# A change to a kernel

A Trainium2 kernel in raw Bass. Each change is traced through the code before it is run; then its result is given, and at the end why.

## The inputs

From the reference program:

~~~python
D_MODEL = 1024
BATCH = 1
SEQ = 256
DEPTH = 2
HEAD_DIM = 64
BLOCK = 128
A_HEADS = 8
A_KV_HEADS = 2
WINDOW = 128
B_HEADS = 8
FOX_BIAS_INIT = 3.0
C_HEADS = 8
IDX_HEADS = 4
IDX_DIM = 64
DSA_TOPK_MAX = 256
D_HEADS = 8
MLA_Q_RANK = 256
MLA_KV_RANK = 128
MLA_NOPE = 64
MLA_ROPE = 32
MLA_V = 64
ROPE_THETA = 10000.0
N_EXPERTS = 16
N_GROUPS = 4
EXPERTS_PER_GROUP = N_EXPERTS // N_GROUPS
TOPK_GROUPS = 1
TOPK_EXPERTS = 2
D_FF_EXPERT = 512
LN_EPS = 1e-5
RMS_EPS = 1e-6
ALPHA = (2 * DEPTH) ** 0.25
BETA = (8 * DEPTH) ** -0.25
N_EVEN = (DEPTH + 1) // 2
N_ODD = DEPTH // 2
MIX_WIDTH = A_HEADS * HEAD_DIM + B_HEADS * HEAD_DIM
EVEN_SIZES = (A_HEADS * HEAD_DIM, A_KV_HEADS * HEAD_DIM, A_KV_HEADS * HEAD_DIM,
              B_HEADS * HEAD_DIM, B_HEADS * HEAD_DIM, B_HEADS * HEAD_DIM, B_HEADS)
EVEN_VALUE_SLOTS = (2, 5)
ODD_VALUE_SLOTS = (2,)
N_SUB = 3
HALF_STEP = 0.5
D_FF = 2816
CONV_WIDTH = 4
EPS = 1e-6
LRU_WIDTH = D_MODEL
LRU_HEADS = 8
LRU_C = 8.0
def setup_inputs(seed=0):
    out = dict(first_inputs(seed))
    for name, value in second_inputs(seed + 1).items():
        if name != "x":
            out[name + "_2"] = value
    return out
def setup_inputs(seed=0):
    import zlib
    import numpy as np
    out = dict(_drawn_inputs(seed))
    spreads = {}
    factors = {'even_b_f': 40.008,
     'even_sinks': 2.713,
     'odd_q_norm': 8.0,
     'odd_kv_norm': 8.0,
     'lru_ba_2': 8.0,
     'lru_bx_2': 8.0,
     'ssd_conv_b_2': 3.327,
     'ssd_d_2': 3.231,
     'mlstm_conv_b_2': 2.97,
     'mlstm_norm_g_2': 2.886,
     'mlstm_skip_2': 4.309}
    for name, (base, spread) in spreads.items():
        noise = np.random.default_rng([zlib.crc32(name.encode()), seed]).standard_normal(out[name].shape)
        drawn = base * np.exp(spread * noise) if base else spread * noise
        out[name] = jnp.asarray(drawn.astype(out[name].dtype))
    for name, factor in factors.items():
        out[name] = (out[name] * factor).astype(out[name].dtype)
    return out
~~~

## The kernel

This version passes the check below. Parts that the changes do not touch are left out, as marked.

~~~python
from contextlib import ExitStack
import numpy as np
import concourse.bass as bass
from concourse import mybir
ALU = mybir.AluOpType
ACT = mybir.ActivationFunctionType
F32 = mybir.dt.float32
F32R = mybir.dt.float32r
AX = mybir.AxisListType
P = 128
T = 256
TT = T // P
D = 1024
KD = D // P
HD = 64
# ... lines 16 to 20 left out
CH = FG // P
NE, DFE = 16, 512
DFF = 2816
MOE_G = 2 * NE
FFN_G = DFF // FG
# ... lines 26 to 37 stand in the diff
    return [m for m, x in enumerate(MOD_POINTS) if x == (i, at)]
# ... lines 39 to 58 left out
C_ID, C_NEGW, C_NEGC, C_CAUS, C_TRIT, C_BD, C_COS, C_SIN, C_TIE, NCONST = np.cumsum(
# ... lines 60 to 64 left out
        self.name, self.kind, self.n, self.u, self.cb, self.ub, self.v2, self.me = name, kind, n, u, cb, ub, v2, me
        self.layer = self.i = self.sub = self.items = self.hs = self.sb = 0
        self.end, self.ln, self.scaled_by_pool = n, 0, False
        self.wb = self.we = self.pb = self.forget_used = 0
        self.pieces, self.used, self.n_proj, self.before = [], [], 0, None
class Head:
    def __init__(self, kind, h, scale, at, q, k, v):
        self.kind, self.h, self.scale, self.at, self.q, self.k, self.v = kind, h, scale, at, q, k, v
GROUPS = {"even": [("window", 0), ("window", 2), ("window", 4), ("window", 6),
# ... lines 74 to 81 left out
    for kind, first in GROUPS[name]:
# ... lines 83 to 135 left out
    items, plan = [], []
    def project(r, w, spans=None):
        src = w.rearrange("(k p) n -> p k n", p=P)
        for lo, hi in spans or [(lo, min(lo + PW, w.shape[1])) for lo in range(0, w.shape[1], PW)]:
# ... lines 140 to 142 left out
        r.n_proj = len(r.pieces)
# ... lines 144 to 191 left out
        r.ln = norms
        if r.kind in ("even", "moe", "odd"):
# ... lines 194 to 196 left out
    for r, after in zip(work, work[1:]):
        after.before = r
    for r, after in zip(plan, plan[1:]):
        r.scaled_by_pool = r.kind in ("even", "moe", "odd") and after.kind in ("even", "moe", "odd")
    return items, plan, v2
def program(nc, a, out):
    items, plan, v2_end = make_plan(a)
    with ExitStack() as ctx:
        sems = {}
        def S(name):
            if name not in sems:
                sems[name] = ctx.enter_context(nc.semaphore(name))
            return sems[name]
# ... lines 210 to 212 left out
        X = sb("X", [P, TT, D])
        XN = sb("XN", [P, TT, D])
        XT = sb("XT", [P, KD, T])
        ROWB = sb("ROWB", [P, 2, D])
        CON = sb("CON", [P, NCONST])
        COL = sb("COL", [P, ROW_TILES * P])
        MOD = sb("MOD", [P, 2, 72])
# ... lines 220 to 222 left out
        RW = sb("RW", [P, KD, NE])
        WF = sb("WF", [P, KD, 8])
        RB = sb("RB", [P, NE])
        SINK = sb("SINK", [P, 8])
        SSDD = sb("SSDD", [P, 8])
        MARKS = sb("MARKS", [1, 128])
        BF = sb("BF", [16, 8])
        WQKV = sb("WQKV", [P, 3, 16, 4])
        WGT = sb("WGT", [P, 4, 2, 8, 4])
        ST = sb("ST", [P, 192])
        NAR = 16192
        WGH, WGL = (sb(n, [P, 2, 2 * KD * P], F32R) for n in ("WGH", "WGL"))
        XTB = sb("XTB", [P, 2, KD, T], F32R)
        XTH, XTL = XTB[:, 0, :, :], XTB[:, 1, :, :]
        with nc.sbuf_tensor("AR", [P, NAR], F32) as AR:
            pass
        WDH, WDL = (sb(n, [P, 2, D], F32R) for n in ("WDH", "WDL"))
        W3H, W3L = (sb(n, [P, PIECE], F32R) for n in ("W3H", "W3L"))
        HTH, HTL = (sb(n, [P, 2, 512], F32R) for n in ("HTH", "HTL"))
# ... lines 242 to 246 left out
        PS = ctx.enter_context(nc.psum_tensor("PS", [P, 8, 512], F32))
        PSY = PS[:, 0:4, :].rearrange("p (t h) n -> p t (h n)", t=TT)
# ... lines 249 to 264 left out
            def c(self, ins):
                self.n += 1
                ins.then_inc(S(self.name), 1)
                self.e.wait_ge(S(self.name), self.n)
# ... lines 269 to 279 left out
        SPW = carve(A1 + 2 * T, 6, T)
# ... lines 281 to 300 left out
        XNF = XN[:, :, :].rearrange("p t d -> p (t d)")
# ... lines 302 to 330 left out
        GA = carve(0, 8, T)
# ... lines 332 to 346 left out
        ACD = carve(11784 + 4096, 64)
        H2_RS = carve(11784 + 2048, 2, T)
        G4 = XNF[:, 0:1536].rearrange("p (k c e) -> p k c e", c=4, e=8)
        K4 = XNF[:, 1536:1792].rearrange("p (k i c) -> p k i c", i=4, c=4)
# ... lines 351 to 361 left out
        SPX = [XN[0:4, 1, i * T:(i + 1) * T] for i in range(4)] + [EM[0:4, 0:T], PM[0:4, 0:T]]
# ... lines 363 to 384 left out
        BLK = [(0, P), (P, MW)]
# ... lines 386 to 392 stand in the diff
                roots += [(r.name, 0), (r.name, 1)]
# ... lines 394 to 401 stand in the diff
        HYB_TILES = [k for lo, hi in HYB_SPANS for k in range(lo // P, -(-hi // P))]
        TILE_OF = {r.name: [(p, j) for p in range(r.n_proj) for j in range(-(-r.pieces[p][3] // P))]
# ... lines 404 to 411 left out
        for n, it in enumerate(items):
# ... lines 413 to 415 left out
            LANDS.append(in_slot[n % SLOTS])
# ... lines 417 to 422 stand in the diff
            if k == KD:
# ... lines 424 to 426 left out
            hi, lo = (W[:, b, 0:k * w].rearrange("p (k w) -> p k w", k=k) for W in (WGH, WGL))
# ... lines 428 to 465 left out
        def _(sp):
# ... lines 467 to 520 left out
            for r in plan:
# ... lines 522 to 525 left out
                else:
# ... lines 527 to 536 stand in the diff
                pool.dma_start(dst, src, allow_slow_non_contiguous=True).then_inc(S(name), 16)
# ... lines 538 to 540 left out
            ld(BF[0:16, 2:3], a["ssd_a_log_2"].rearrange("a h -> h a"), "small_load")
# ... lines 542 to 561 stand in the diff
                src = a[name].rearrange(f"{' '.join(names)} -> ({' '.join(names)})").rearrange("(r c) -> r c", c=P)
                done = 0
                while done < n:
                    t, q = divmod(at + done, P)
                    m = min(n - done, P - q)
# ... lines 567 to 573 stand in the diff
            gmul(K4, K4, bc(WQKV[:, 0, :, :].unsqueeze(2), (P, 16, 4, 4)), ALU.mult).then_inc(S("fold"), 1)
            pool.wait_ge(S("fold"), 2)
            gmul(G4[:, :, 0:2, :], G4[:, :, 0:2, :], G4[:, :, 2:4, :], ALU.add).then_inc(S("fold"), 1)
# ... lines 577 to 587 left out
            for n, r in enumerate(plan):
# ... lines 589 to 641 left out
# ... lines 642 to 648 stand in the diff
# ... lines 649 to 664 left out
        def _(pe):
            mm = nc.tensor.matmul
            def columns():
                pe.wait_ge(S("con_load"), 16)
                pe.wait_ge(S("rows_load"), 16 * N_ROWS[0])
                for t in range(ROW_TILES):
                    m = min(P, NROWS - t * P)
                    nc.tensor.transpose(PS[:, 4 + t, 0:m], ROWS_IN[0:m, t * P:(t + 1) * P], ID[0:m, 0:m])\
                      .then_inc(S("cols_ps"), 1)
# ... lines 674 to 687 left out
            def out_piece(r, p, k0, split):
# ... lines 689 to 710 stand in the diff
                    pe.wait_ge(S("piece_lo"), r.pb + p + 1)
                    _, hi, lo = piece(r, p)
# ... lines 713 to 800 left out
            def forget_gates(r):
# ... lines 802 to 805 left out
                ins.then_inc(S("w_used"), 1)
            def even(r):
# ... lines 808 to 815 stand in the diff
# ... lines 816 to 863 left out
            def hidden_layer(r, beside):
                turn = MOD_TURNS.get(r.name)
                def gate_up(j):
# ... lines 867 to 870 left out
                    for m in range(2):
                        for k in range(KD):
# ... lines 873 to 875 left out
                            for q, (w_, x_) in enumerate(((WGH, XTH), (WGH, XTL), (WGL, XTH))):
# ... lines 877 to 907 stand in the diff
                    pe.wait_ge(S("mod_out"), turn)
# ... lines 909 to 914 stand in the diff
# ... lines 915 to 917 left out
            def moe(r):
                base, units, picks = N_PIECE * r.me, N_UNIT * r.me, (NE - DENSE) * r.me
                turn = MOD_TURNS[r.name]
# ... lines 921 to 1086 left out
                def slot_read(i):
                    if i == 2:
# ... lines 1089 to 1095 stand in the diff
                                 start=k == 0, stop=k == KD - 1)
# ... lines 1097 to 1139 left out
                scattered(NE - 2)
# ... lines 1141 to 1146 stand in the diff
            def mod(r):
# ... lines 1148 to 1330 left out
        BN = ST[:, 0:24].rearrange("p (t h s) -> p t h s", t=TT, h=2)
        MV = ST[:, 24:28].rearrange("p (t s) -> p t s", t=TT)
        EPSC, SD, RSTD, SSQ = ST[:, 28:30], ST[:, 30:32], ST[:, 32:34], ST[:, 34:36]
# ... lines 1334 to 1346 left out
        ENM = ST[:, 152:160].rearrange("p (t h) -> p t h", t=TT)
# ... lines 1348 to 1353 stand in the diff
            L = Lane(act, "act")
            c = L.c
            count = {"var": 0, "xres": 0, "sp": 0, "tile": 0, "ssq": 0}
            f = nc.scalar.activation
            def root_of_variance(eps):
# ... lines 1359 to 1364 stand in the diff
                    count["xres"] += 1
# ... lines 1366 to 1373 stand in the diff
                f(e, a_, ACT.Exp, scale=-1.0).then_inc(S("sp_e"), 1)
            def trn_out(r, u, mod=False, norm=False):
                for k in range(KD):
                    act.wait_ge(S("xt_ps"), 4 * u + k // 2 + 1)
                    src = PS[:, 4 + k // 2, (k % 2) * T:(k % 2 + 1) * T]
                    if mod:
                        i = r.layer * 3 + r.sub
                        f(XT[:, k, :], src, ACT.Identity, scale=MODA[:, i, k:k + 1],
                          bias=MOD[:, r.layer, r.sub * 24 + k:r.sub * 24 + k + 1]).then_inc(S("xt"), 1)
                    elif norm and r is not plan[0]:
                        n = {"moe0": 0, "odd": 1, "moe1": 2}[r.name] * KD + k
                        f(XT[:, k, :], src, ACT.Identity, scale=col("ln_g", n), bias=col("ln_b", n))\
                            .then_inc(S("xt"), 1)
                    else:
# ... lines 1388 to 1395 stand in the diff
                n = r.pieces[p][0]
                act.wait_ge(S(f"w_land{n % SLOTS}"), LANDS[n])
                if p >= 2:
                    act.wait_ge(S("w_used"), r.used[p - 2])
# ... lines 1400 to 1406 stand in the diff
                if r.kind == "moe":
                    expert_high(r, 0)
                    expert_high(r, 1)
                elif r.items:
                    split_high(r, 0, True)
                else:
                    high(r, 0)
                    high(r, 1)
# ... lines 1415 to 1468 left out
                              accum_out=SM[:, b, t:t + 1]).then_inc(S("p"), 1)
# ... lines 1470 to 1477 stand in the diff
                      PS[:, 4 * (i % 2):4 * (i % 2) + 4, :].rearrange("p (t h) n -> p t (h n)", t=TT)[:, :, 0:PW],
                      ACT.Copy).then_inc(S("tm_even"), 1)
# ... lines 1480 to 1490 stand in the diff
                    for p in range(3 * i, 3 * i + 3):
                        high(r, p + 2)
                    act.wait_ge(S("w_used"), r.used[3 * i + 2])
# ... lines 1494 to 1515 left out
                f(DKV.rearrange("p t h d -> p t (h d)"),
                  PS[:, 0:4, :].rearrange("p (t h) n -> p t (h n)", t=TT), ACT.Copy).then_inc(S("dqkv"), 1)
                attention(r, units_of("odd"))
                trn_out(r, r.u + 1)
# ... lines 1520 to 1526 stand in the diff
                q = TURN * MOD_TURNS[r.name] + m
                turn, k = q // TURN, q % TURN
                if q >= 2:
                    act.wait_ge(S("mod_acc"), q - 1)
                src = a["ada_w_2"][turn // 9, k * P:(k + 1) * P, AW * (turn % 9):AW * (turn % 9 + 1)]
                act.dma_start(ADW[:, q % 2, :], src).then_inc(S(f"mod_land{q % 2}"), 16)
# ... lines 1533 to 1545 left out
            def split_high(r, j, gate_up):
# ... lines 1547 to 1559 left out
                else:
# ... lines 1561 to 1563 left out
                    f(WDH[:, b, :], dn, ACT.Copy).then_inc(S("hi_dn"), 1)
            def hidden_start(r):
                split_high(r, 1, True)
# ... lines 1567 to 1578 stand in the diff
# ... lines 1579 to 1583 left out
                    if exists(r, j, 1):
# ... lines 1585 to 1592 stand in the diff
                    expert_high(r, PIECE_AT[i, what, h] + 4)
# ... lines 1594 to 1645 left out
# ... lines 1646 to 1652 stand in the diff
# ... lines 1653 to 1696 left out
                for i in range(PACK, NE):
# ... lines 1698 to 1705 left out
# ... lines 1706 to 1720 stand in the diff
                pass
            def tap(r, f_, raw, banks, dst, w, b, n, i):
                act.wait_ge(S("w_used"), r.wb + f_ + 1)
# ... lines 1724 to 1809 left out
            def mlstm(r):
# ... lines 1811 to 1851 left out
                for p in range(r.n_proj, len(r.pieces)):
                    high(r, p + 2)
# ... lines 1854 to 1860 stand in the diff
                final()
        @block.vector
        def _(dve):
# ... lines 1864 to 1866 left out
            count, marks = {"sp": 0}, [0]
            def mark():
                marks[0] += 1
                return V.memset(MARKS[0:1, marks[0]:marks[0] + 1], 0.0)
            def ts(out_, in_, s1, s2=None, o1=ALU.mult, o2=None):
                return V.tensor_scalar(out_, in_, s1, s2, o1, o2) if o2 is not None else \
                    V.tensor_scalar(out_, in_, s1, s2, o1)
            def tt(out_, x_, y_, op=ALU.mult):
                return V.tensor_tensor(out_, x_, y_, op)
            def stt(out_, x_, s, y_, o1, o2):
                return V.scalar_tensor_tensor(out=out_, in0=x_, scalar=s, in1=y_, op0=o1, op1=o2)
            def inverse(rstd, sd, name, what):
                dve.wait_ge(S("sd"), ROOT_AT[name, what])
                c(V.reciprocal(rstd, sd))
# ... lines 1881 to 1900 left out
            def low(r, p):
                if p >= len(r.pieces):
                    return
                dve.wait_ge(S("piece_hi"), r.pb + p + 1)
                raw, hi, lo = piece(r, p)
                tt(lo, raw, hi.bitcast(F32), ALU.subtract).then_inc(S("piece_lo"), 1)
            def first_low(r, m):
                if r.kind == "moe":
                    expert_low(r, m)
                elif r.items:
                    split_low(r, m, True)
                else:
                    low(r, m)
            def expert_low(r, p):
# ... lines 1915 to 1917 left out
                raw, hi, lo = expert_piece(r, p)
                tt(lo, raw, hi.bitcast(F32), ALU.subtract).then_inc(S("m_lo"), 1)
            def split_tiles(n, k0, src):
                V.tensor_copy(XTH[:, k0:k0 + 2, :], src).then_inc(S("x_high"), 1)
                dve.wait_ge(S("x_high"), n + 1)
                tt(XTL[:, k0:k0 + 2, :], src, XTH[:, k0:k0 + 2, :].bitcast(F32), ALU.subtract).then_inc(S("x_low"), 1)
# ... lines 1924 to 1961 stand in the diff
                mark().then_inc(S("diag"), 1)
            def residual_gate(r):
                dve.wait_ge(S("row"), r.v2 + 1)
                for t in range(TT):
                    if t == 0:
                        dve.wait_ge(S("y0"), work.index(r) + 1)
                    else:
# ... lines 1969 to 1974 stand in the diff
# ... lines 1975 to 2019 left out
            def columns():
                for t in range(ROW_TILES):
                    m = min(P, NROWS - t * P)
                    dve.wait_ge(S("cols_ps"), t + 1)
                    V.tensor_copy(COL[:, t * P:t * P + m], PS[:, 4 + t, 0:m]).then_inc(S("cols"), 1)
                dve.wait_ge(S("cols"), ROW_TILES)
                mark().then_inc(S("cols_done"), 1)
            def even(r):
                dve.wait_ge(S("x_load"), 32)
                for t in range(TT):
                    mark().then_inc(S(f"xn{t}"), 1)
# ... lines 2031 to 2061 stand in the diff
                residual_norm(r)
            def rope(dst1, dst2, x1, x2, cos, sin, s4):
                for s_, (x_, y_) in zip(s4, ((x1, cos), (x2, sin), (x1, sin), (x2, cos))):
                    c(tt(s_, x_, y_))
# ... lines 2066 to 2073 stand in the diff
                V.memset(QK[96:P, :, :], 0.0)
# ... lines 2075 to 2129 left out
            def route(r):
                v = [RT[:, k, :].rearrange("p (t e) -> p t e", t=TT) for k in range(12)]
                aff, sel, one1, one2, tmp, w = v[0], v[1], v[2], v[3], v[4], v[5]
# ... lines 2133 to 2139 stand in the diff
                    c(tt(RP[:, :, :, k], q[:, :, :, i], q[:, :, :, j], ALU.add))
# ... lines 2141 to 2152 left out
                c(V.tensor_reduce(m, w, AX.X, ALU.add))
# ... lines 2154 to 2160 stand in the diff
                c(tt(CMP, bc(KEY.unsqueeze(1), (P, 15, 15)), bc(KEY.unsqueeze(2), (P, 15, 15)), ALU.is_gt))
# ... lines 2162 to 2194 left out
            def mod_out(turn, src):
                w = AW // P
                dve.wait_ge(S("mod_ps"), turn + 1)
                tt(MOD[:, turn // 9, w * (turn % 9):w * (turn % 9 + 1)], src, col("ada_b_2", w * turn, w), ALU.add)\
                    .then_inc(S("mod_out"), 1)
            def hidden_layer(r):
                turn = MOD_TURNS.get(r.name)
                def hidden(j):
# ... lines 2203 to 2209 left out
                    if j >= 2:
                        dve.wait_ge(S("w_used"), r.wb + j - 1)
# ... lines 2212 to 2223 stand in the diff
                    if exists(r, j, 1):
# ... lines 2225 to 2233 left out
            def moe(r):
                base, units, picks = N_PIECE * r.me, N_UNIT * r.me, (NE - DENSE) * r.me
                turn = MOD_TURNS[r.name]
                def after(i, what, h):
                    expert_low(r, PIECE_AT[i, what, h] + 4)
# ... lines 2239 to 2291 left out
                    ins.then_inc(S("m_s"), 1)
# ... lines 2293 to 2300 stand in the diff
                    expert_low(r, p)
# ... lines 2302 to 2388 left out
            def modulation(r):
                subs = MOD_SUBS[r.name]
                dve.wait_ge(S("mod_out"), 3 * (subs[-1] + 1))
                for i in subs:
                    l, s = divmod(i, 3)
                    c(stt(MODA[:, i, :], MOD[:, l, 24 * s + 8:24 * s + 16], 1.0, col("norm_g_2", 8 * i, 8),
                          ALU.add, ALU.mult))
                    c(ts(MODG[:, i, :], MOD[:, l, 24 * s + 16:24 * s + 24], 1.0, 1.0 if s == 1 else 0.5,
                         ALU.add, ALU.mult))
# ... lines 2398 to 2513 left out
            def mlstm(r):
# ... lines 2515 to 2597 left out
                for q in range(1, 4):
# ... lines 2599 to 2612 stand in the diff
            dve.wait_ge(S("con_load"), 16)
# ... lines 2614 to 2617 left out
            if FINAL:
                final()
# ... lines 2620 to 2626 stand in the diff
# ... lines 2627 to 2635 left out
~~~

## The check

Each version is built for the chip and then run in the instruction-level simulator with its race detector on. The run must end, and the outputs must be finite and agree with the reference within bounds. A version can fail by a data race, a semaphore race, a deadlock, NaN or inf, wrong values, a read of memory that it has not written, or a refusal by the build. The simulator fills memory that was never written with NaN and refuses most reads of bytes that still belong to an earlier tile.

## Change 1, to the kernel above

~~~diff
--- before.py
+++ after.py
@@ -26,12 +26,13 @@
 TURN = 8
 AW = D
 MOD_TURNS = {"moe0": 0, "moe1": 3, "ffn00": 6, "ffn01": 10, "ffn10": 14}
-MOD_SUBS = {"moe1": (0, 1), "ffn00": (2,), "ffn01": (3,), "ffn10": (4, 5)}
+MOD_SUBS = {"moe1": (0,), "ffn00": (1, 2), "ffn01": (3,), "ffn10": (4,), "mlstm": (5,)}
+LAST_TURN = {"moe0": 2, "moe1": 5, "ffn00": 9, "ffn01": 13, "ffn10": 17}
 DENSE = 4
 PACK = 8
 PIECE = 2048
 N_PIECE = 6 * NE
-MOD_SLOTS = (2, 5, 8)
+MOD_SLOTS = (2, 5)
 MOD_POINTS = [(1, at) for at in range(6)] + [(2, 0), (2, 1)] + [(3, at) for at in range(6)] + [(4, 4)] * 2 + \
     [(5, 4)] * 2 + [(i, at) for i in (6, 7) for at in (1, 4, 4)]
 def mod_at(i, at):
@@ -386,7 +387,7 @@
         roots = []
         for r in plan:
             if r.kind in ("ffn", "hyb", "mlstm"):
-                roots.append((r.name, "begin"))
+                roots += [(r.name, f"begin{t}") for t in range(TT)]
             if r.name == "odd":
                 roots.append((r.name, "q"))
             if r.name == "hyb":
@@ -394,8 +395,8 @@
             if r.name == "mlstm":
                 roots += [(r.name, h) for h in range(4)]
             if r.kind in ("even", "odd", "moe"):
-                roots.append((r.name, "ln"))
-        roots.append(("final", "begin"))
+                roots += [(r.name, f"ln{t}") for t in range(TT)]
+        roots += [("final", f"begin{t}") for t in range(TT)]
         ROOT_AT = {x: n + 1 for n, x in enumerate(roots)}
         work = [r for r in plan if r.kind != "mod"]
         AFTER = {r.name: after for r, after in zip(work, work[1:])}
@@ -417,6 +418,8 @@
             GU_LANDS.append(gu_slot[n % SLOTS])
         def exists(r, j, ahead):
             return j + ahead < CH * r.items
+        def early(r):
+            return bool(r.before and r.before.items) and (r.items > 0 or len(r.pieces) % 2 == 0)
         def piece(r, p):
             n, width, c, w, k = r.pieces[p]
             b = (p + len(r.pieces)) % 2
@@ -527,10 +530,11 @@
                     for n in range(r.n, r.end):
                         freed(n - SLOTS)
                         load(n % SLOTS, items[n])
-            sp.wait_ge(S("final"), 1)
-            sp.dma_start(out[0].rearrange("(t p) d -> p t d", p=P), XN[:, :, :]).then_inc(S("stored"), 16)
-            sp.wait_ge(S("stored"), 16)
-        N_SMALL, N_ROWS, N_FOLD = 30, [0], 10
+            for t in range(TT):
+                sp.wait_ge(S("final"), t + 1)
+                sp.dma_start(out[0][t * P:(t + 1) * P, :], XN[:, t, :]).then_inc(S("stored"), 16)
+            sp.wait_ge(S("stored"), 16 * TT)
+        N_SMALL, N_LATER, N_ROWS, N_FOLD = 7, 23, [0], 10
         @block.gpsimd
         def _(pool):
             def ld(dst, src, name):
@@ -542,20 +546,6 @@
             ld(BF[0:4, 3:4], a["mlstm_b_gates_2"][:, 0:4].rearrange("a h -> h a"), "small_load")
             ld(BF[0:4, 4:5], a["mlstm_b_gates_2"][:, 4:8].rearrange("a h -> h a"), "small_load")
             ld(SINK[:, :], a["even_sinks"][0].partition_broadcast(P), "small_load")
-            ld(RB[:, :], a["router_b"].partition_broadcast(P), "small_load")
-            ld(RW[:, :, :], a["router_w"].rearrange("(k p) e -> p k e", p=P), "small_load")
-            for half in range(2):
-                ld(SSDD[64 * half:64 * half + 64, :],
-                   a["ssd_d_2"][0].rearrange("(t h) -> h t", h=2)[half].partition_broadcast(64), "small_load")
-            for i, w in enumerate(("mlstm_wq_2", "mlstm_wk_2", "mlstm_wv_2")):
-                ld(WQKV[:, i, :, :], a[w][0].rearrange("(t n) i o -> (n i) t o", t=16), "small_load")
-            for i in range(4):
-                for w in range(3):
-                    ld(G4[i::4, 16 * w:16 * w + 16, :, :].rearrange("n k c e -> n k (c e)"),
-                       a["mlstm_w_gates_2"][0][2048 * w:2048 * (w + 1), :].rearrange("(t n c) e -> n t (c e)", n=32, c=4),
-                       "small_load")
-                ld(K4[i::4, :, :, :].rearrange("n k i c -> n k (i c)"),
-                   a["mlstm_wk_2"][0].rearrange("(t n) i o -> n t (i o)", n=32), "small_load")
             for name, (at, n) in ROWS.items():
                 shape = a[name].shape
                 names = "abcde"[:len(shape)]
@@ -567,7 +557,22 @@
                     ld(ROWS_IN[q:q + m, t * P:(t + 1) * P], src[done:done + m, :], "rows_load")
                     N_ROWS[0] += 1
                     done += m
-            pool.wait_ge(S("small_load"), 16 * N_SMALL)
+            pool.wait_ge(S("piece_hi"), 3)
+            ld(RB[:, :], a["router_b"].partition_broadcast(P), "later_load")
+            ld(RW[:, :, :], a["router_w"].rearrange("(k p) e -> p k e", p=P), "later_load")
+            for half in range(2):
+                ld(SSDD[64 * half:64 * half + 64, :],
+                   a["ssd_d_2"][0].rearrange("(t h) -> h t", h=2)[half].partition_broadcast(64), "later_load")
+            for i, w in enumerate(("mlstm_wq_2", "mlstm_wk_2", "mlstm_wv_2")):
+                ld(WQKV[:, i, :, :], a[w][0].rearrange("(t n) i o -> (n i) t o", t=16), "later_load")
+            for i in range(4):
+                for w in range(3):
+                    ld(G4[i::4, 16 * w:16 * w + 16, :, :].rearrange("n k c e -> n k (c e)"),
+                       a["mlstm_w_gates_2"][0][2048 * w:2048 * (w + 1), :].rearrange("(t n c) e -> n t (c e)", n=32, c=4),
+                       "later_load")
+                ld(K4[i::4, :, :, :].rearrange("n k i c -> n k (i c)"),
+                   a["mlstm_wk_2"][0].rearrange("(t n) i o -> n t (i o)", n=32), "later_load")
+            pool.wait_ge(S("later_load"), 16 * N_LATER)
             gmul = nc.gpsimd.tensor_tensor
             by_row = WQKV[:, :, :, :].rearrange("p w t c -> p (w t) c")
             gmul(G4, G4, bc(by_row.unsqueeze(3), (P, 48, 4, 8)), ALU.mult).then_inc(S("fold"), 1)
@@ -642,7 +647,7 @@
                 if r.name == "mlstm":
                     pool.wait_ge(S("w_used"), r.wb)
                     pool.wait_ge(S("xt_ps"), 4 * (r.u + 1))
-                    pool.wait_ge(S("small_load"), 16 * N_SMALL)
+                    pool.wait_ge(S("later_load"), 16 * N_LATER)
                     for h in range(4):
                         if h == 2:
                             pool.wait_ge(S("row_ps"), r.v2 + 1)
@@ -689,22 +694,25 @@
                 pe.wait_ge(S("piece_lo"), r.pb + p + 1)
                 pe.wait_ge(S("x_low"), split + k0 // 2 + 1)
                 _, hi, lo = piece(r, p)
-                for k in range(2):
-                    for t in range(TT):
-                        for q, (x_, w_) in enumerate(((XTH, hi), (XTH, lo), (XTL, hi))):
-                            for h in range(2):
-                                if p == len(r.pieces) - 1 and k == 1 and t == 1 and q == 0 and h == 0:
-                                    ins.then_inc(S("y0"), 1)
-                                ins = mm(PSY[:, t, 512 * h:512 * h + 512], x_[:, k0 + k, t * P:(t + 1) * P],
-                                         w_[:, k, 512 * h:512 * h + 512], start=p == r.n_proj and k == 0 and q == 0,
-                                         stop=p == len(r.pieces) - 1 and k == 1 and q == 2, skip_group_check=True)
+                last = p == len(r.pieces) - 1
+                by_k = [(k, t) for k in range(2) for t in range(TT)]
+                for k, t in sorted(by_k, key=lambda x: x[1]) if last else by_k:
+                    if last and k == 0 and t == 1:
+                        ins.then_inc(S("y0"), 1)
+                    for q, (x_, w_) in enumerate(((XTH, hi), (XTH, lo), (XTL, hi))):
+                        for h in range(2):
+                            ins = mm(PSY[:, t, 512 * h:512 * h + 512], x_[:, k0 + k, t * P:(t + 1) * P],
+                                     w_[:, k, 512 * h:512 * h + 512], start=p == r.n_proj and k == 0 and q == 0,
+                                     stop=last and k == 1 and q == 2, skip_group_check=True)
                 ins.then_inc(S("w_used"), 1)
             def project(r, evac):
                 for p in range(r.n_proj):
                     w, i, c0 = r.pieces[p][3], p // 3, PC * (p % 3)
-                    if p == 6:
+                    if r.kind == "even" and p == 6:
                         forget_gates(r)
-                    if p == 8:
+                    if r.kind == "even" and p == 8:
+                        pe.wait_ge(S("tm_even"), 2)
+                        columns()
                         pe.wait_ge(S("forget"), 1)
                     if c0 == 0 and i >= 2:
                         pe.wait_ge(S(evac), i - 1)
@@ -808,8 +816,6 @@
                 trn(r.u, X)
                 pe.wait_ge(S("xt"), 8 * (r.u + 1))
                 project(r, "tm_even")
-                pe.wait_ge(S("tm_even"), 2)
-                columns()
                 pe.wait_ge(S("ct"), 1)
                 pe.wait_ge(S("cols"), ROW_TILES)
                 for t in range(TT):
@@ -877,31 +883,45 @@
                                 ins = mm(PS[:, 4 + b, m * T:(m + 1) * T], w_[:, b, w], x_[:, k, :],
                                          start=k == 0 and q == 0, stop=k == KD - 1 and q == 2)
                     ins.then_inc(S("gate_up"), 1)
-                def down(j):
+                def ready(j):
                     pe.wait_ge(S("lo_dn"), r.cb + j + 1)
                     pe.wait_ge(S("hidden"), r.cb + j + 1)
-                    first = j == 0
+                def rows(j, t, terms):
                     last = not exists(r, j, 1)
                     b = j % 2
-                    for t in range(TT):
-                        for q, (h_, w_) in enumerate(((HTH, WDH), (HTH, WDL), (HTL, WDH))):
-                            for h in range(2):
-                                if last and t == 1 and q == 0 and h == 0:
-                                    ins.then_inc(S("y0"), 1)
-                                ins = mm(PSY[:, t, 512 * h:512 * h + 512], h_[:, b, t * P:(t + 1) * P],
-                                         w_[:, b, 512 * h:512 * h + 512], start=first and q == 0,
-                                         stop=last and q == 2, skip_group_check=True)
-                    ins.then_inc(S("w_used"), 1)
+                    for q in terms:
+                        h_, w_ = ((HTH, WDH), (HTH, WDL), (HTL, WDH))[q]
+                        for h in range(2):
+                            ins = mm(PSY[:, t, 512 * h:512 * h + 512], h_[:, b, t * P:(t + 1) * P],
+                                     w_[:, b, 512 * h:512 * h + 512], start=j == 0 and q == 0,
+                                     stop=last and q == 2, skip_group_check=True)
+                    return ins
+                def down(j):
+                    ready(j)
+                    rows(j, 0, (0, 1, 2))
+                    rows(j, 1, (0, 1, 2)).then_inc(S("w_used"), 1)
+                def last_downs(j):
+                    ready(j)
+                    rows(j, 0, (0, 1, 2))
+                    rows(j, 1, (0,))
+                    ready(j + 1)
+                    rows(j + 1, 0, (0, 1, 2)).then_inc(S("y0"), 1)
+                    rows(j, 1, (1, 2)).then_inc(S("w_used"), 1)
+                    rows(j + 1, 1, (0, 1, 2)).then_inc(S("w_used"), 1)
                 gate_up(0)
                 beside()
                 for j in range(CH * r.items):
                     if exists(r, j, 1):
                         gate_up(j + 1)
-                    if turn is not None and j % 5 == 4 and j < 20:
+                    if turn is not None and j % 5 == 4 and j < 15:
                         if j == 4:
                             pe.wait_ge(S("row"), r.v2 + 1)
                         mod_sums(turn + j // 5, PS[:, 6, 0:AW // P])
-                    down(j)
+                    if exists(r, j, 2):
+                        down(j)
+                    elif exists(r, j, 1):
+                        last_downs(j)
+                last_sums(r)
             def mod_sums(turn, dst):
                 pe.wait_ge(S("mod_acc"), TURN * (turn + 1))
                 if turn:
@@ -909,6 +929,9 @@
                 for m in range(AW // P):
                     ins = mm(dst[:, m:m + 1], ADC[:, m * P:(m + 1) * P], ONES[:, 0:1], start=True, stop=True)
                 ins.then_inc(S("mod_ps"), 1)
+            def last_sums(r):
+                if r.name in LAST_TURN:
+                    mod_sums(LAST_TURN[r.name], PS[:, 6, 0:AW // P])
             def gate_row(r):
                 pe.wait_ge(S("diag"), r.v2 + 1)
                 for j in range(2):
@@ -1089,7 +1112,7 @@
                         pe.wait_ge(S("m_route"), 5 * r.me + 5)
                 trn(r.u, X)
                 pe.wait_ge(S("xt"), 8 * (r.u + 1))
-                pe.wait_ge(S("small_load"), 16 * N_SMALL)
+                pe.wait_ge(S("later_load"), 16 * N_LATER)
                 for t in range(TT):
                     for k in range(KD):
                         ins = mm(PS[:, 0, NE * t:NE * t + NE], XT[:, k, t * P:(t + 1) * P], RW[:, k, :],
@@ -1141,6 +1164,7 @@
                 down_picked(NE - 1, 0)
                 down_picked(NE - 1, 1)
                 scattered(NE - 1)
+                last_sums(r)
             def ffn(r):
                 trn(r.u, XN)
                 hidden_layer(r, lambda: gate_row(r))
@@ -1348,6 +1372,7 @@
         GTOK = ST[:, 160:176].rearrange("p (m t h) -> p m t h", m=2, t=TT)
         DEN = ST[:, 176:178]
         M8 = ST[:, 178:186]
+        NMR0 = ST[:, 186:187]
         M8B = ST[:, 104:112]
         @block.scalar
         def _(act):
@@ -1359,6 +1384,14 @@
                 count["var"] += 1
                 act.wait_ge(S("var"), count["var"])
                 f(SD, MV[:, :, 1], ACT.Sqrt, bias=eps).then_inc(S("sd"), 1)
+            def norm_roots(r):
+                for t in range(TT):
+                    count["var"] += 1
+                    act.wait_ge(S("var"), count["var"])
+                    f(SD[:, t:t + 1], MV[:, t, 1:2], ACT.Sqrt, bias=EPSC[:, 0:1]).then_inc(S("sd"), 1)
+                    if t == 0 and r.scaled_by_pool:
+                        act.wait_ge(S("norm_in"), r.ln + 1)
+                        f(X[:, 0, :], X[:, 0, :], ACT.Identity, scale=RSTD[:, 0:1], bias=NMR0).then_inc(S("xn0"), 1)
             def root_of_squares():
                 f(ST[0:1, 94:95], EPSC[0:1, 1:2], ACT.Sqrt)
                 for t in range(TT):
@@ -1366,8 +1399,8 @@
                     act.wait_ge(S("xres"), count["xres"])
                     f(XN[:, t, :], X[:, t, :], ACT.Square, scale=D ** -0.5, accum_out=SSQ[:, t:t + 1])\
                         .then_inc(S("ssq"), 1)
-                act.wait_ge(S("ssq"), count["xres"])
-                f(SD, SSQ, ACT.Sqrt, bias=EPSC[:, 1:2]).then_inc(S("sd"), 1)
+                    act.wait_ge(S("ssq"), count["xres"])
+                    f(SD[:, t:t + 1], SSQ[:, t:t + 1], ACT.Sqrt, bias=EPSC[:, 1:2]).then_inc(S("sd"), 1)
             def softplus_exp(e, a_):
                 count["sp"] += 1
                 act.wait_ge(S("sp_a"), count["sp"])
@@ -1388,8 +1421,6 @@
                         f(XT[:, k, :], src, ACT.Copy).then_inc(S("xt"), 1)
             def squares(r):
                 root_of_squares()
-                act.wait_ge(S("rstd"), r.v2 + 1)
-                f(XN[:, 1, :], X[:, 1, :], ACT.Copy, scale=RSTD[:, 1:2]).then_inc(S("xn1"), 1)
             def high(r, p):
                 if p >= len(r.pieces):
                     return
@@ -1400,7 +1431,7 @@
                 elif r.before and r.before.kind == "moe":
                     act.wait_ge(S("m_used"), N_PIECE * (r.before.me + 1) - 2)
                 elif r.cb:
-                    act.wait_ge(S("gate_up"), r.cb)
+                    act.wait_ge(S("gate_up"), r.cb - 1 + (p + len(r.pieces)) % 2)
                 raw, hi, _ = piece(r, p)
                 f(hi, raw, ACT.Copy).then_inc(S("piece_hi"), 1)
             def prepare(r):
@@ -1470,8 +1501,9 @@
             def even(r):
                 trn_out(r, r.u)
                 prepare(r)
+                act.dma_start(CON[:, P:NCONST], a["const"][:, P:NCONST]).then_inc(S("con_load"), 16)
                 for i in range(3):
-                    for p in range(3 * i, 3 * i + 3):
+                    for p in range(3 * i, 3 * i + 3 if i < 2 else 8):
                         high(r, p + 2)
                     act.wait_ge(S("w_used"), r.used[3 * i + 2])
                     f(TM[:, :, PW * i:PW * (i + 1)],
@@ -1480,11 +1512,12 @@
                     if i == 1:
                         softplus_exp(SPW[0:8, 2, :], SPW[0:8, 1, :])
                 attention(r, units_of("even"))
+                high(r, r.n_proj + 1)
                 trn_out(r, r.u + 1)
                 for p in range(r.n_proj, len(r.pieces)):
                     high(r, p + 2)
                 prepare(AFTER[r.name])
-                root_of_variance(EPSC[:, 0:1])
+                norm_roots(r)
             def odd(r):
                 trn_out(r, r.u, norm=True)
                 for i, w in enumerate((PW, ODD_IN - PW)):
@@ -1520,7 +1553,7 @@
                 for p in range(r.n_proj, len(r.pieces)):
                     high(r, p + 2)
                 prepare(AFTER[r.name])
-                root_of_variance(EPSC[:, 0:1])
+                norm_roots(r)
             def mod_load(r, m):
                 if m >= TURN * (3 if r.kind == "moe" else 4):
                     return
@@ -1567,12 +1600,15 @@
                 if r.wb:
                     act.wait_ge(S("w_used"), r.wb)
                 split_high(r, 0, False)
-                if r.name in MOD_TURNS:
-                    mod_load(r, 0)
-                    mod_load(r, 1)
             def hidden_layer(r):
                 modulated = r.name in MOD_TURNS
+                after = AFTER[r.name] if r.name in AFTER else None
                 for j in range(CH * r.items):
+                    if after and early(after) and not exists(r, j, 1):
+                        if after.items:
+                            split_high(after, 0, True)
+                        else:
+                            high(after, 0)
                     act.wait_ge(S("gate_up"), r.cb + j + 1)
                     if j >= 2:
                         act.wait_ge(S("hidden"), r.cb + j - 1)
@@ -1585,8 +1621,10 @@
                         split_high(r, j + 1, False)
                     if modulated and (j + 1) % 5 < 4:
                         mod_load(r, TURN * ((j + 1) // 5) + 2 * ((j + 1) % 5))
-                if r.name in AFTER:
-                    prepare(AFTER[r.name])
+                if after and not after.items:
+                    if not early(after):
+                        high(after, 0)
+                    high(after, 1)
             def moe(r):
                 base, units, picks = N_PIECE * r.me, N_UNIT * r.me, (NE - DENSE) * r.me
                 def after(i, what, h):
@@ -1646,7 +1684,7 @@
                 expert_high(r, 3)
                 act.wait_ge(S("m_route_ps"), 3 * r.me + 1)
                 f(RT[:, 0, :], PS[:, 0, 0:TT * NE], ACT.Sigmoid).then_inc(S("m_prep"), 1)
-                act.wait_ge(S("con_load"), 16 + 32 * (r.me + 1))
+                act.wait_ge(S("con_load"), 32 + 32 * (r.me + 1))
                 f(TRI[:, :], TRI_IN, ACT.Copy).then_inc(S("m_prep"), 1)
                 act.wait_ge(S("x_low"), r.sb + KD // 2)
                 after(0, "up", 0)
@@ -1706,15 +1744,18 @@
                     after(i - 1, "down", 0)
                     sums_high(i - 1)
                     packed_silu(i)
+                    after(i - 1, "down", 1)
                     packed_high(i)
-                    after(i - 1, "down", 1)
                 sums_high(NE - 1)
                 prepare(AFTER[r.name])
-                root_of_variance(EPSC[:, 0:1])
+                norm_roots(r)
             def ffn(r):
+                if r.name in MOD_TURNS:
+                    mod_load(r, 0)
+                    mod_load(r, 1)
                 squares(r)
+                trn_out(r, r.u, True)
                 hidden_start(r)
-                trn_out(r, r.u, True)
                 gate_row_out(r)
                 hidden_layer(r)
             def mod(r):
@@ -1854,7 +1895,7 @@
                 prepare(AFTER[r.name])
             def final():
                 root_of_squares()
-            act.dma_start(CON[:, :], a["const"][:, 0:NCONST]).then_inc(S("con_load"), 16)
+            act.dma_start(CON[:, 0:P], a["const"][:, 0:P]).then_inc(S("con_load"), 16)
             for r in plan:
                 {"even": even, "odd": odd, "moe": moe, "mod": mod, "ffn": ffn, "hyb": hyb, "mlstm": mlstm}[r.kind](r)
             if FINAL:
@@ -1924,38 +1965,44 @@
             def residual_norm(r):
                 if r.ln:
                     dve.wait_ge(S("x_ready"), r.ln)
+                def finish(t):
+                    inverse(RSTD[:, t:t + 1], SD[:, t:t + 1], r.name, f"ln{t}")
+                    if not r.scaled_by_pool:
+                        stt(X[:, t, :], X[:, t, :], RSTD[:, t:t + 1], ROWB[:, 1, :], ALU.mult, ALU.add)\
+                            .then_inc(S("xres"), 1)
+                    elif t == 0:
+                        stt(NMR0, MV[:, 0, 0:1], -1.0, RSTD[:, 0:1], ALU.mult, ALU.mult).then_inc(S("norm_in"), 1)
+                    else:
+                        ts(X[:, t, :], X[:, t, :], MV[:, t, 0:1], RSTD[:, t:t + 1], ALU.subtract, ALU.mult)\
+                            .then_inc(S("xn1"), 1)
                 for t in range(TT):
                     if t == 0:
                         dve.wait_ge(S("y0"), work.index(r) + 1)
                     else:
                         dve.wait_ge(S("w_used"), r.we)
                     c(stt(X[:, t, :], X[:, t, :], ALPHA, PSY[:, t, :], ALU.mult, ALU.add))
+                    if t:
+                        finish(0)
                     V.bn_stats(BN[:, t, 0, :], X[:, t, 0:512])
                     c(V.bn_stats(BN[:, t, 1, :], X[:, t, 512:1024]))
-                    ins = V.bn_aggr(MV[:, t, :], BN[:, t, :, :])
-                    if t == 0:
-                        c(ins)
-                ins.then_inc(S("var"), 1)
-                inverse(RSTD, SD, r.name, "ln")
-                for t in range(TT):
-                    ts(X[:, t, :], X[:, t, :], MV[:, t, 0:1], RSTD[:, t:t + 1], ALU.subtract, ALU.mult)\
-                        .then_inc(S(f"normed{t}"), 1)
-                for t in range(TT):
-                    dve.wait_ge(S(f"normed{t}"), r.ln + 1)
+                    c(V.bn_aggr(MV[:, t, :], BN[:, t, :, :]))
+                    mark().then_inc(S("var"), 1)
+                    if not r.scaled_by_pool:
+                        dve.wait_ge(S("ln_load"), 32 * (r.ln + 1))
+                        c(stt(X[:, t, :], X[:, t, :], MV[:, t, 0:1], ROWB[:, 0, :], ALU.subtract, ALU.mult))
+                if r.name in LAST_TURN:
+                    mod_out(LAST_TURN[r.name], PS[:, 6, 0:AW // P])
+                finish(1)
                 if r.scaled_by_pool:
                     return
-                dve.wait_ge(S("ln_load"), 32 * (r.ln + 1))
-                for t in range(TT):
-                    c(tt(X[:, t, :], X[:, t, :], ROWB[:, 0, :]))
-                    tt(X[:, t, :], X[:, t, :], ROWB[:, 1, :], ALU.add).then_inc(S("xres"), 1)
                 dve.wait_ge(S("xres"), TT)
                 mark().then_inc(S("x_ready"), 1)
             def begin(r):
-                dve.wait_ge(S("sd"), ROOT_AT[r.name, "begin"])
-                V.reciprocal(RSTD, SD).then_inc(S("rstd"), 1)
-                dve.wait_ge(S("rstd"), r.v2 + 1)
-                ts(XN[:, 0, :], X[:, 0, :], RSTD[:, 0:1]).then_inc(S("xn0"), 1)
-                first_low(r, 0)
+                for t in range(TT):
+                    inverse(RSTD[:, t:t + 1], SD[:, t:t + 1], r.name, f"begin{t}")
+                    ts(XN[:, t, :], X[:, t, :], RSTD[:, t:t + 1]).then_inc(S(f"xn{t}"), 1)
+                if not early(r):
+                    first_low(r, 0)
             def diagonals(r):
                 i = r.layer * 3 + r.sub
                 c(tt(DG, bc(ID.unsqueeze(1), (P, KD, P)), bc(MODG[:, i, :].unsqueeze(2), (P, KD, P))))
@@ -1969,6 +2016,8 @@
                         dve.wait_ge(S("w_used"), r.we)
                     c(tt(XN[:, t, :], PSY[:, t, :], ROWB[:, 0, :]))
                     tt(X[:, t, :], X[:, t, :], XN[:, t, :], ALU.add).then_inc(S("xres"), 1)
+                if r.name in LAST_TURN:
+                    mod_out(LAST_TURN[r.name], PS[:, 6, 0:AW // P])
                 dve.wait_ge(S("xres"), TT * (r.v2 + 2))
             def attention(r, units, beside=None):
                 n = len(units)
@@ -2031,31 +2080,38 @@
                 first_low(r, 0)
                 split_x(r)
                 first_low(r, 1)
-                for p in range(6):
-                    low(r, p + 2)
+                low(r, 2)
                 V.memset(QF[HD:P, :, :], 0.0)
+                low(r, 3)
                 V.memset(KF[HD:P, :, :], 0.0)
                 c(V.memset(KZ, 0.0))
+                low(r, 4)
                 V.tensor_copy(QF[HD:HD + 8, :, :], bc(ID[HD:HD + 8, HD:HD + 8].unsqueeze(2), (8, 8, T)))
-                dve.wait_ge(S("w_used"), r.forget_used)
                 dve.wait_ge(S("small_load"), 16 * N_SMALL)
                 c(ts(NSINK, SINK[:, :], -1.0))
+                for p in range(5, 8):
+                    low(r, p)
+                dve.wait_ge(S("w_used"), r.forget_used)
                 ts(SPW[0:8, 0, :], PS[0:8, 3, 0:T], -1.0, BF[0:8, 0:1], ALU.mult, ALU.subtract).then_inc(S("forget"), 1)
                 dve.wait_ge(S("forget"), 1)
-                softplus(SPW[0:8, 5, :], *[SPW[0:8, k, :] for k in range(5)])
+                def last_low(k):
+                    if k == 1:
+                        low(r, 8)
+                softplus(SPW[0:8, 5, :], *[SPW[0:8, k, :] for k in range(5)], beside=last_low)
                 c(V.tensor_tensor_scan(NCT[0:8, :], ONES[0:8, :], SPW[0:8, 5, :], 0.0, ALU.mult, ALU.add))
                 ts(CT[0:8, :], NCT[0:8, :], -1.0).then_inc(S("ct"), 1)
                 V.tensor_copy(KF[HD:HD + 8, :, :], bc(NCT[0:8, :].unsqueeze(1), (8, 4, T)))
-                for p in range(6, r.n_proj):
-                    low(r, p + 2)
                 columns()
+                low(r, 9)
                 dve.wait_ge(S("ct_ps"), 1)
                 V.tensor_copy(CTOK.rearrange("p t h -> p (t h)"), PS[:, 4, 0:16]).then_inc(S("ctok"), 1)
                 dve.wait_ge(S("ctok"), 1)
+                dve.wait_ge(S("con_load"), 32)
                 dve.wait_ge(S("fold"), N_FOLD)
                 attention(r, units_of("even"))
                 for t in range(TT):
                     mark().then_inc(S(f"xn{t}"), 1)
+                low(r, r.n_proj + 1)
                 split_x(r, True)
                 for p in range(r.n_proj, len(r.pieces)):
                     low(r, p + 2)
@@ -2066,8 +2122,6 @@
                 c(tt(dst1, s4[0], s4[1], ALU.subtract))
                 c(tt(dst2, s4[2], s4[3], ALU.add))
             def odd(r):
-                for t in range(TT):
-                    mark().then_inc(S(f"xn{t}"), 1)
                 first_low(r, 0)
                 split_x(r)
                 first_low(r, 1)
@@ -2133,7 +2187,7 @@
                 grp, gone, gtmp = v[6][:, :, 0:4], v[7][:, :, 0:4], v[8][:, :, 0:4]
                 m = RT[:, 9, 0:2]
                 dve.wait_ge(S("m_prep"), 2 * r.me + 1)
-                dve.wait_ge(S("small_load"), 16 * N_SMALL)
+                dve.wait_ge(S("later_load"), 16 * N_LATER)
                 c(tt(sel, aff, bc(RB[:, :].unsqueeze(1), (P, TT, NE)), ALU.add))
                 q = sel.rearrange("p t (g e) -> p t g e", g=4)
                 for k, (i, j) in enumerate(((0, 1), (0, 2), (0, 3), (1, 2), (1, 3), (2, 3))):
@@ -2154,7 +2208,7 @@
                 c(V.reciprocal(m, m))
                 c(tt(v[11], w, bc(m.unsqueeze(2), (P, TT, NE))))
             def rank(r):
-                dve.wait_ge(S("con_load"), 16 + 32 * (r.me + 1))
+                dve.wait_ge(S("con_load"), 32 + 32 * (r.me + 1))
                 dve.wait_ge(S("m_route_ps"), 3 * r.me + 2)
                 c(stt(KEY, PS[:, 1, 1:NE], 16.0, EID, ALU.mult, ALU.subtract))
                 mark().then_inc(S("m_route"), 1)
@@ -2212,12 +2266,15 @@
                     then(tt(HR[:, b, :], SG[:, b, :], PS[:, 4 + b, T:2 * T]))
                     then(V.tensor_copy(HTH[:, b, 0:T], HR[:, b, :]))
                     tt(HTL[:, b, 0:T], HR[:, b, :], HTH[:, b, 0:T].bitcast(F32), ALU.subtract).then_inc(S("hidden"), 1)
+                after = AFTER[r.name] if r.name in AFTER else None
                 for j in range(CH * r.items):
+                    if after and early(after) and not exists(r, j, 1):
+                        first_low(after, 0)
                     q = TURN * (turn + j // 5) + 2 * (j % 5) if turn is not None and j % 5 < 4 and j < 20 else None
                     hidden(j)
                     if exists(r, j, 2):
                         split_low(r, j + 2, True)
-                    if turn is not None and j % 5 == 0 and 5 <= j <= 20:
+                    if turn is not None and j % 5 == 0 and 5 <= j <= 15:
                         mod_out(turn + j // 5 - 1, PS[:, 6, 0:AW // P])
                     if q is not None:
                         mod_product(q)
@@ -2293,8 +2350,6 @@
                 def products(i, at):
                     for m in mod_at(i, at):
                         mod_product(TURN * turn + m)
-                for t in range(TT):
-                    mark().then_inc(S(f"xn{t}"), 1)
                 first_low(r, 0)
                 split_x(r)
                 for p in range(1, 4):
@@ -2599,14 +2654,14 @@
                     out_split(q)
                 low(r, r.n_proj + 6)
                 low(r, r.n_proj + 7)
+                modulation(r)
                 residual_gate(r)
             def final():
-                inverse(RSTD, SD, "final", "begin")
                 dve.wait_ge(S("late_load"), 80)
                 for t in range(TT):
-                    c(ts(XN[:, t, :], X[:, t, :], RSTD[:, t:t + 1]))
-                    c(tt(XN[:, t, :], XN[:, t, :], ROWB[:, 1, :]))
-                mark().then_inc(S("final"), 1)
+                    inverse(RSTD[:, t:t + 1], SD[:, t:t + 1], "final", f"begin{t}")
+                    stt(XN[:, t, :], X[:, t, :], RSTD[:, t:t + 1], ROWB[:, 1, :], ALU.mult, ALU.mult)\
+                        .then_inc(S("final"), 1)
             c(V.memset(ONES[:, :], 1.0))
             V.memset(EPSC[:, 0:1], LN_EPS)
             c(V.memset(EPSC[:, 1:2], EPS))
@@ -2620,7 +2675,7 @@
             else:
                 for t in range(TT):
                     c(V.tensor_copy(XN[:, t, :], X[:, t, :]))
-                mark().then_inc(S("final"), 1)
+                    mark().then_inc(S("final"), 1)
 def kernel(**inputs):
     import concourse.bacc as bacc
     from concourse.bass_utils import run_bass_kernel_spmd
~~~

### Trace

1. Hunks, in diff order.
   - Constants: `MOD_SUBS` and `MOD_SLOTS` change; `LAST_TURN` is new.
   - `ROOT_AT`: roots are split per tile (`begin0/1`, `ln0/1`); `early(r)` is new.
   - SP: two final stores, `stored` 32.
   - Pool: 23 loads move to `later_load`, behind `piece_hi` 3.
   - PE: `out_piece` order, `columns()` inside `project`, `last_downs`, `last_sums` (PSUM bank 6).
   - ACT: `NMR0` = `ST[:, 186:187]`, `norm_roots`, per-tile `root_of_squares`, gated `high`, split CON load (`con_load` 16, 32), early weight splits, moved `mod_load` and `packed_high`.
   - DVE: `residual_norm`, `begin`, late `mod_out`, order in `even`, removed `xn` marks in `odd` and `moe`, per-tile `final`.

2. Load counts. The moved loads are RB 1, RW 1, SSDD 2, WQKV 3, and 4·(3+1) = 16 for G4 and K4, which makes 23; 30 − 23 = 7. Can `piece_hi` 3 wait on the pool? `high(r, 2)` needs `used[0]`, hence piece 0 and XT; no printed line there needs `later_load`. Readers of RB, RW and the mlstm weights wait for `later_load` 368, and DVE waits for `fold` 10 before attention. Closed.

3. CON halves. ID is columns 0:P. ACT issues the second DMA after `trn_out`, whose transposes needed ID, so the first has landed. DVE waits for 32 before attention. The moe waits rise by 16 to 32+32·(me+1). The two increments never overlap in flight. Attention's own reads on other engines are left out.

4. `even` pieces. ACT does high 2..4, evacuates unit 0, does high 5..7, evacuates unit 1 (`tm_even` 2), then `softplus_exp`, then high 8 and 9. DVE does low 0..7, `forget`, and then low 8 inside `softplus(..., beside=last_low)`. Low 8 needs `piece_hi` 9, which ACT gives only after `sp_a`. The body of `softplus` is left out, so whether k == 1 falls after `sp_a` cannot be read. PE at p == 8 waits for `tm_even` 2, so banks 4 to 7 are free for `columns()`, and then for `forget`. High 10 moves after attention and needs `used[8]`; low 10 follows the `xn` marks. No printed cycle.

5. `out_piece` and `last_downs`. For the last piece the order is tile 0 with k 0,1, then tile 1; `y0` sits on tile 0's last matmul. `start` stays at k 0, q 0, once per bank. In the hidden layer there are 22 chunks: j = 20 runs `gate_up(21)` and `last_downs(20)`, and j = 21 runs nothing. `ready(21)` needs `hidden(21)`, which waits for `w_used` at `r.wb + 20`, given by `down(19)`. No cycle. `y0` comes after both chunks' tile 0 rows, while the remaining writes go to banks 2 and 3 and DVE reads banks 0 and 1. Closed.

6. Early splits. At j = 21 ACT has already waited for gate_up 21 in the j = 20 trip, so buffer 0 is no longer read. A piece 0 in buffer 0 waits for `r.cb - 1`; buffer 1 waits for `r.cb`. DVE runs `first_low(after, 0)` once there, and `begin` skips it under `early`. The matching ACT call precedes its `gate_up` wait. Closed for the printed lines.

7. Modulation counts. For an ffn layer, sums run at j = 4, 9, 14 and outs at j = 5, 10, 15; the fourth turn is `LAST_TURN`, 6+3 = 9, 13, 17. For moe it is 2 and 5. `MOD_SUBS` waits: moe1 3, ffn00 9, ffn01 12, ffn10 15, mlstm 18; each turn is out by the end of the named layer. Next, who reads bank 6 last?

8. The late `mod_out` in an ffn layer. PE writes `PS[:, 6, 0:8]` in `last_sums`; DVE reads it in `residual_gate`, and only afterwards does `begin` give `xn0` and `xn1`. The next `trn` into banks 4 to 7 is therefore behind the read. Closed. For moe1, which is not `scaled_by_pool`, the next `xn` also comes from `begin`. Closed.

9. The same for moe0, whose successor odd makes it `scaled_by_pool`. DVE at t = 1 adds the residual, then `finish(0)`: `stt(NMR0, ...).then_inc(S("norm_in"), 1)`. Then come two `bn_stats`, `bn_aggr`, the `var` mark, then `mod_out(2, PS[:, 6, 0:8])`, then `finish(1)` with `xn1`. ACT: `act.wait_ge(S("norm_in"), r.ln + 1)`, then the write of `X[:, 0, :]` with `.then_inc(S("xn0"), 1)`. So `xn0` depends on `norm_in`, which precedes the bank 6 read; nothing in that chain waits for `mod_out`.

10. What may PE do after `xn0`? Its stream is moe0's `last_sums`, then odd, which transposes X into `PS[:, 4 + k // 2, (k % 2) * T ...]`, as `trn_out` reads it. For k = 4, tile 0, that is bank 6, columns 0:128, covering columns 0:8. PE's next wait on `mod_out` is in the next `mod_sums`, printed nowhere before odd's transposes. The body of `trn` is left out. If it takes tile 0 for all k after `xn0`, the bank 6 write is unordered with the DVE read. If k is outermost, `xn1` intervenes and the read is ordered. The old `odd` marked both `xn0` and `xn1` before anything, so neither order mattered then. The per-tile semaphores, and ACT's new early `xn0`, gain something only with tile outermost.

11. Is it also a bank hazard? The Trainium skill on PSUM says a TensorE write and a VectorE read of one bank and quadrant at the same time raise `PSUM_COLLISION`, without any arbitration. So even disjoint columns would need the order.

12. Remaining norm chain. `sd` counts follow `roots`. RSTD and MV are completed by `c` before `NMR0` is formed, and ACT reads it after `norm_in`. X tile 0's statistics are finished before ACT rewrites it. For moe1, `xres` is 2 after both tiles. Any other tenants of `ST[:, 186]` would be in left-out lines; M8 ends at 186.

13. Final. `inverse` for tile t, then the `stt` into `XN[:, t, :]` giving `final` t+1; each store waits for its own count, and `stored` reaches 32. The ACT Square into XN tile t precedes `sd` for that tile. Closed. The moved `after(i - 1, "down", 1)` depends on left-out PE lines.

14. Weighing. Counts, buffers and the chunk pipeline close on the printed lines. The open fault is at the moe0-to-odd boundary: `xn0` releases tile 0's transposes into bank 6 before DVE's `mod_out(2)` read is ordered. It rests on tile-outermost order in `trn`, which the per-tile semaphores make likely. The forecast is a data race on PSUM bank 6; the `beside` position in `softplus` is a lesser risk.

Verdict before the run: it fails with a data race (chance of passing: 36 in 100).

### Result

The version failed with a data race.

~~~text
PsumBankConflict: PSUM bank conflict (core 0): DVE READ(PS) and the earlier PE WRITE(PS) both use PSUM bank 6, partitions 0-31, and nothing orders them: the earlier instruction is PE instruction #2429 and engine DVE is only synchronized with PE instructions through #2423.
Prior Instruction I-4417 :  PE Matmult out=[dt.float32@PS_set+3328:[[4096, 128], [1, 128]]] in=[dt.float32@CON_set:[[1872, 128], [1, 128]], dt.float32@X_set+640:[[2048, 128], [1, 128]]] start_tensor_calc=True stop_tensor_calc=True is_transpose=True tile_size=(128, 128) tile_position=(0, 0) 
Current Instruction I-19990 : DVE TensorTensor wait:S[mod_ps]>=3 out=[dt.float32@MOD_set+16:[[144, 128], [1, 8]]] in=[dt.float32@PS_set+3072:[[4096, 128], [1, 8]], dt.float32@COL_set+16:[[512, 128], [1, 8]]] op=AluOpType.add  update:S[mod_out]++1
~~~

## Trying a fix

Steps 9 and 10 found this fault. Address 3328 is bank 6, column 256, and `X_set+640` is tile 0, k = 5: odd's transpose. The read at 3072, waiting for `mod_ps` 3, is moe0's `mod_out(2)`. The read must precede `norm_in`; `residual_gate` already has it before `begin`.

~~~diff
--- before.py
+++ after.py
@@ -1983,4 +1983,6 @@
                     c(stt(X[:, t, :], X[:, t, :], ALPHA, PSY[:, t, :], ALU.mult, ALU.add))
                     if t:
+                        if r.name in LAST_TURN:
+                            mod_out(LAST_TURN[r.name], PS[:, 6, 0:AW // P])
                         finish(0)
                     V.bn_stats(BN[:, t, 0, :], X[:, t, 0:512])
@@ -1991,6 +1993,4 @@
                         dve.wait_ge(S("ln_load"), 32 * (r.ln + 1))
                         c(stt(X[:, t, :], X[:, t, :], MV[:, t, 0:1], ROWB[:, 0, :], ALU.subtract, ALU.mult))
-                if r.name in LAST_TURN:
-                    mod_out(LAST_TURN[r.name], PS[:, 6, 0:AW // P])
                 finish(1)
                 if r.scaled_by_pool:
~~~

DVE now reads bank 6 before the reciprocal and the `norm_in` increment of `finish(0)`, so the chain `norm_in`, `xn0`, transpose orders PE's write behind the read. No count changes. The added wait for `mod_ps` before `finish(0)` should not close a cycle, because the printed `last_sums` needs nothing that `finish(0)` releases. The main risk is a second fault in odd or a later layer, which this stop hid. Chance of passing: 77 in 100.

The patched version passed the check.

The pass confirms that the read of bank 6 is now ordered before the transposes; it was not run on a chip. This cures the fault. "The read must precede `norm_in`" is too strong: a PE wait on `mod_out` at the end of `last_sums` would also order the pair. In moe0 and moe1 `finish(0)` now waits for `mod_ps`, though moe1 already had the order through `begin`.

## Why change 1 failed

The Trainium skill on PSUM decides by bank and quadrant, not by address, so disjoint columns need an order as well. DVE is strict FIFO, and a read issued before `finish(0)` is therefore ahead of every hand-off that follows from it. Before the change, the DVE code of `odd` marked both `xn0` and `xn1` itself, after all of moe0's DVE work. A chip would be at risk too: the skill says TensorE writing and VectorE reading one bank and quadrant together raise `PSUM_COLLISION` and mostly return wrong data.

The trace in hindsight. Step 10, resting on step 9's chain, decided it, and both hold. Step 10 leaned on the left-out body of `trn`, with "If it takes tile 0 for all k after `xn0`". The result supports that order: the write it names belongs to tile 0 and came without the read's order. Step 10 followed k = 4, which overlaps the read columns; the reported k = 5 is disjoint, the case that step 11 covers.

The patched version keeps the `beside` call in `softplus` (step 4) and the `packed_high` move (step 13) untouched, so both doubts are settled for the check.

To carry over. When a single hand-off is split per tile, check every read of a PSUM bank that the early tile's consumer will rewrite. The read must be ordered before that rewrite, most simply by placing it ahead of the increment that releases the tile, and disjoint columns of the same bank and quadrant still need an order, one way or the other.
